# A change to a kernel

A Trainium2 kernel in raw Bass. Each change is traced through the code before it is run; then its result is given, and at the end why.

## The inputs

From the reference program:

~~~python
D_MODEL = 2048
BATCH = 1
SEQ = 256
DEPTH = 2
DEC_BATCH = 8
DEC_SEQ = 8
PAST_LEN = 2048
PAGE_SIZE = 128
N_A_LAYERS = DEPTH // 2
N_B_LAYERS = DEPTH - N_A_LAYERS
CONV_A_WIDTH = 31
FFN_CONV_WIDTH = 3
D_FF = ((8 * D_MODEL // 3 + 255) // 256) * 256
HEAD_DIM = 64
N_HEADS = D_MODEL // HEAD_DIM
N_KV_HEADS = max(1, N_HEADS // 8)
GROUP = N_HEADS // N_KV_HEADS
WINDOW = 128
BLOCK = WINDOW
DN_ALPHA = (2.0 * DEPTH) ** 0.25
DN_BETA = (8.0 * DEPTH) ** -0.25
LN_EPS = 1e-5
NEG_BIG = -1e30
kernel_name = 'yoco_conformer_swa_sink_decoder_step'
_drawn_inputs = setup_inputs
def setup_inputs(seed: int = 0) -> dict:
    key = jax.random.key(seed)
    ks = jax.random.split(key, 32)
    nrm = lambda k, shape, scale: jax.random.normal(k, shape, dtype=jnp.float32) * scale
    D, F, KVW = D_MODEL, D_FF, N_KV_HEADS * HEAD_DIM
    return {
        'x_prompt': nrm(ks[0], (BATCH, SEQ, D), 1.0),
        'x_sample': nrm(ks[1], (DEC_BATCH, DEC_SEQ, D), 1.0),
        'state_conv_a': nrm(ks[2], (N_A_LAYERS, DEC_BATCH, CONV_A_WIDTH - 1, D), 0.5),
        'state_ffn_conv': nrm(ks[3], (DEPTH, DEC_BATCH, FFN_CONV_WIDTH - 1, F), 1.0),
        'cache_k_win': nrm(ks[4], (DEC_BATCH, WINDOW, N_KV_HEADS, HEAD_DIM), 1.0),
        'cache_v_win': nrm(ks[5], (DEC_BATCH, WINDOW, N_KV_HEADS, HEAD_DIM), 1.0),
        'a_w_in': nrm(ks[6], (N_A_LAYERS, D, 2 * D), D ** -0.5),
        'a_b_in': nrm(ks[7], (N_A_LAYERS, 2 * D), 0.02),
        'a_w_dw': nrm(ks[8], (N_A_LAYERS, CONV_A_WIDTH, D), CONV_A_WIDTH ** -0.5),
        'a_b_dw': nrm(ks[9], (N_A_LAYERS, D), 0.02),
        'a_norm_g': 1.0 + nrm(ks[10], (N_A_LAYERS, D), 0.02),
        'a_norm_b': nrm(ks[11], (N_A_LAYERS, D), 0.02),
        'a_w_out': nrm(ks[12], (N_A_LAYERS, D, D), D ** -0.5 * DN_BETA),
        'a_b_out': nrm(ks[13], (N_A_LAYERS, D), 0.02),
        'w_kv': nrm(ks[14], (D, 2 * KVW), D ** -0.5),
        'b_w_q': nrm(ks[15], (N_B_LAYERS, D, N_HEADS * HEAD_DIM), D ** -0.5),
        'b_sinks': nrm(ks[16], (N_B_LAYERS, N_HEADS), 0.5),
        'b_w_o': nrm(ks[17], (N_B_LAYERS, N_HEADS * HEAD_DIM, D), (N_HEADS * HEAD_DIM) ** -0.5 * DN_BETA),
        'f_w_up': nrm(ks[18], (DEPTH, D, 2 * F), D ** -0.5),
        'f_w_dw': nrm(ks[19], (DEPTH, FFN_CONV_WIDTH, F), FFN_CONV_WIDTH ** -0.5),
        'f_b_dw': nrm(ks[20], (DEPTH, F), 0.02),
        'f_w_down': nrm(ks[21], (DEPTH, F, D), F ** -0.5 * DN_BETA),
        'ln_mix_g': 1.0 + nrm(ks[22], (DEPTH, D), 0.02),
        'ln_mix_b': nrm(ks[23], (DEPTH, D), 0.02),
        'ln_ffn_g': 1.0 + nrm(ks[24], (DEPTH, D), 0.02),
        'ln_ffn_b': nrm(ks[25], (DEPTH, D), 0.02),
    }
def setup_inputs(seed=0):
    import zlib
    import numpy as np
    out = dict(_drawn_inputs(seed))
    spreads = {}
    factors = {'a_b_dw': 5.772,
     'a_norm_g': 8.0,
     'a_norm_b': 8.0,
     'a_b_out': 3.623,
     'b_sinks': 4.59,
     'f_b_dw': 8.0}
    for name, (base, spread) in spreads.items():
        noise = np.random.default_rng([zlib.crc32(name.encode()), seed]).standard_normal(out[name].shape)
        drawn = base * np.exp(spread * noise) if base else spread * noise
        out[name] = __import__('jax').numpy.asarray(drawn.astype(out[name].dtype))
    for name, factor in factors.items():
        out[name] = (out[name] * factor).astype(out[name].dtype)
    return out
~~~

## The kernel

This version passes the check below. Parts that the changes do not touch are left out, as marked.

~~~python
from contextlib import ExitStack, nullcontext
from collections import namedtuple
import numpy as np
import concourse.bass as bass
from concourse import mybir
F32 = mybir.dt.float32
F32R = mybir.dt.float32r
ALU = mybir.AluOpType
ACT = mybir.ActivationFunctionType
AXX = mybir.AxisListType.X
P = 128
D = 2048
KD = D // P
SEQ = 256
NB, NQ = 8, 8
NS = NB * NQ
T = SEQ + NS
# ... lines 18 to 20 left out
LAYERS = 2
CW = 31
HIST = CW - 1
FW = 3
SEG = 8
NSEG = T // SEG
PSEG = SEQ // SEG
SEGW = HIST + SEG
HD = 64
NH = 32
WINDOW = 128
SKEYS = WINDOW + NQ
ALPHA = float((2.0 * LAYERS) ** 0.25)
EPS = 1e-5
QSCALE = float(HD ** -0.5)
# ... lines 36 to 40 left out
MASKED = 1e35
TX = T + 2
DEFERRED = 7
# ... lines 44 to 46 left out
GQ = KD // 2
UNITS = 2
ROUNDS = 2 * NB // UNITS
Phase = namedtuple("Phase", "name base groups kt")
def phases():
    out, base = {}, 0
    order = [("w_in", 2 * KD, 8), ("w_out", KD, 8)]
    for l in range(LAYERS):
        if l == 1:
            order += [("w_kv", 4, 8), ("w_q", KD, 8), ("w_o0", KD, 4), ("w_o1", KD, 4)]
        for h in range(2):
            order += [(f"up{l}{h}", 2 * HALF, 8), (f"down{l}{h}", KD, HALF // 2)]
    for name, groups, kt in order:
        out[name] = Phase(name, base, groups, kt)
        base += groups
    return out
PARAMS = [("b_in", (2 * KD, 1)), ("w_dw", (KD, CW)), ("b_dw", (KD, 1)), ("norm_g", (KD, 1)), ("norm_b", (KD, 1)),
# ... lines 64 to 71 stand in the diff
        n = int(np.prod(shape))
        out[name] = (at, n, shape)
        at += n
    return out, at
def trunk_kernel(nc, io):
    ph = phases()
    pcols, n_params = columns(PARAMS)
    ccols, n_consts = columns(CONSTS)
    with ExitStack() as ctx:
        def sb(name, shape, dt=F32):
            return ctx.enter_context(nc.sbuf_tensor(name, shape, dt))
        def sem(name):
            return ctx.enter_context(nc.semaphore(name))
        def bank(name):
# ... lines 86 to 99 left out
        probs_t = rows4[:, :, :].rearrange("p a b -> p (a b)")[:, 0:6 * P]
        ffn_in = sb("ffn_in", [P, KF, NB, FW - 1])
        ffn_out = sb("ffn_out", [P, KF, NB + 1, FW - 1])
        gate_s = sb("gate_s", [P, NB, FW - 1 + NQ])
        with nc.sbuf_tensor("conv_y", [P, KD, T], F32) as conv_y, \
                nc.sbuf_tensor("u_pad", [P, HIST + T], F32) as u_pad, \
                nc.sbuf_tensor("u_seg", [P, NSEG, SEGW], F32) as u_seg, \
                nc.sbuf_tensor("hist", [P, KD, NB, HIST], F32) as hist, \
# ... lines 108 to 114 stand in the diff
                nc.sbuf_tensor("qo", [P, KD, T], F32) as qo, \
                nc.sbuf_tensor("q_st", [P, 2, SEQ], F32) as q_st, \
                nc.sbuf_tensor("q_s", [P, 2, NB, 8, NQ], F32) as q_s, \
                nc.sbuf_tensor("probs", [P, 2, 3, P], F32) as probs, \
                nc.sbuf_tensor("smx", [P, 6, 6], F32) as smx, \
                nc.sbuf_tensor("mrow", [P, T], F32) as mrow:
            pass
        with nc.sbuf_tensor("behind_h", [P, DEFERRED, 2, T], F32R), \
                nc.sbuf_tensor("ux", [P, 2, KD, TX], F32R) as ux:
# ... lines 124 to 128 left out
        acc = [bank("acc0"), bank("acc1")]
        sc = [bank("sc0"), bank("sc1")]
        pt = [bank("pt0"), bank("pt1")]
        ot = bank("ot")
        st = bank("st")
# ... lines 134 to 136 left out
        def const(name):
            a, n, shape = ccols[name]
            v = consts[:, a:a + n]
            return v.rearrange("p (i t) -> p i t", t=shape[1]) if len(shape) == 2 else v
        ident, ones_mean, ones_tile = const("ident"), const("ones_mean"), const("ones_tile")
        v_t = work[:, :, :]
        probs_s = [ffn_out[:, :, :, :].rearrange("p a b c -> p (a b c)")[:, b * UNITS * SKEYS:(b + 1) * UNITS * SKEYS]
                   .rearrange("p (u k) -> p u k", u=UNITS) for b in range(2)]
        work_flat = work[:, :, :].rearrange("p a b -> p (a b)")
        s_probs_t, s_probs_tn = work_flat[:, 0:UNITS * P], work_flat[:, UNITS * P:2 * UNITS * P]
# ... lines 147 to 151 left out
        raw_loaded = [sem(f"raw_loaded{s}") for s in range(4)]
        hi_ready, lo_ready = sem("hi_ready"), sem("lo_ready")
        multiplied = sem("multiplied")
        bank_read = [sem("bank_read0"), sem("bank_read1")]
        x_loaded = [sem(f"x_loaded{b}") for b in range(NBT)]
        tables_loaded = sem("tables_loaded")
        rhs_hi_ready, rhs_ready = sem("rhs_hi_ready"), sem("rhs_ready")
        zero_ready = sem("zero_ready")
        hist_loaded, state_saved, useg_built = sem("hist_loaded"), sem("state_saved"), sem("useg_built")
        prod_ready, parts_joined = sem("prod_ready"), sem("parts_joined")
        products_summed, sum_taken = sem("products_summed"), sem("sum_taken")
        dve_taps, pool_taps, conv0_done = sem("dve_taps"), sem("pool_taps"), sem("conv0_done")
        shift_ready, shift_taken, shifted = sem("shift_ready"), sem("shift_taken"), sem("shifted")
        squared, square_added = sem("squared"), sem("square_added")
        sum_added, sq_added = sem("sum_added"), sem("sq_added")
        mean_taken = sem("mean_taken")
        mean_ready, mean_squared, moments_ready = sem("mean_ready"), sem("mean_squared"), sem("moments_ready")
        var_ready, std_ready, rstd_ready = sem("var_ready"), sem("std_ready"), sem("rstd_ready")
        centered, scaled, applied = sem("centered"), sem("scaled"), sem("applied")
        ffn_in_loaded, ffn_out_saved = sem("ffn_in_loaded"), sem("ffn_out_saved")
        gate_taken, taps_done, gelu_done = sem("gate_taken"), sem("taps_done"), sem("gelu_done")
# ... lines 173 to 178 stand in the diff
        s_scores_ready, s_scores_read, s_step = sem("s_scores_ready"), sem("s_scores_read"), sem("s_step")
        s_exp_done, s_turned, s_taken = sem("s_exp_done"), sem("s_turned"), sem("s_taken")
        s_out_ready, s_out_read = sem("s_out_ready"), sem("s_out_read")
        att_hi_ready, att_ready = sem("att_hi_ready"), sem("att_ready")
        last_applied, y_saved = sem("last_applied"), sem("y_saved")
        ux_hi_ready, ux_ready, rows_ready = sem("ux_hi_ready"), sem("ux_ready"), sem("rows_ready")
        fix_step, gate_fixed = sem("fix_step"), sem("gate_fixed")
        mid_fix, mid_scaled, mid_shifted, mid_applied = (sem(f"mid_{n}") for n in ("fix", "scaled", "shifted", "applied"))
        late_scaled, late_shifted = sem("late_scaled"), sem("late_shifted")
        late_applied, late_hi_ready, late_ready = sem("late_applied"), sem("late_hi_ready"), sem("late_ready")
# ... lines 189 to 195 left out
            return chunk(p, ip, par_, 0) + 2
        def bank_count(p, ip):
            return p.base // 2 + ip + 1
        RHS_X, RHS_CONV = 0, NBT
        ATT = [(slice(0, 2), slice(0, SEQ)), (slice(2, GQ), slice(0, SEQ)), (slice(0, GQ), slice(SEQ, T)),
# ... lines 201 to 206 stand in the diff
        def over_tiles(row, n):
            return bass.AP(row.tensor, row.offset, [row.ap[0], [0, n], [1, T]])
        order = list(ph.values())
        after = {a.name: b for a, b in zip(order, order[1:])}
        block = ctx.enter_context(nc.Block())
        @block.sync
        def _(sp):
            def load(p, ip, par_, wait=True, chunks=(0, 1)):
                for j in chunks:
# ... lines 216 to 219 left out
                    sp.dma_start(w_raw[:, slot, 0:n], io[p.name][2 * ip + par_, :, j * n:(j + 1) * n]
                                 ).then_inc(raw_loaded[slot], 16)
            for p in order:
                first = 0
                if p.base == 0:
                    def load_x(b):
                        lo, hi = BATCHES[b]
                        sp.dma_start(xr[:, lo:hi, :], io["x"][:, lo:hi, :]).then_inc(x_loaded[b], 16)
# ... lines 228 to 238 left out
                    sp.dma_start(params[:, :], io["params"]).then_inc(tables_loaded, 16)
                    sp.dma_start(consts[:, :], io["consts"]).then_inc(tables_loaded, 16)
                    sp.dma_start(hist[:, 0, :, :], io["conv_state"][:, 0]).then_inc(hist_loaded, 16)
                    load(p, 1, 1)
                    sp.dma_start(hist[:, 1:KD, :, :], io["conv_state"][:, 1:KD]).then_inc(hist_loaded, 16)
# ... lines 244 to 246 left out
            for lo, hi in BATCHES[2:]:
# ... lines 248 to 252 left out
                sp.dma_start(io["y"][:, lo:hi, :], xr[:, lo:hi, :]).then_inc(y_saved, 16)
            sp.wait_ge(y_saved, 16 * (NBT - 2))
        @block.gpsimd
        def _(pool):
            def conv_taps(i):
                for n in range(1, POOL_TAPS):
# ... lines 259 to 261 left out
                    pool.tensor_tensor(prods[:, n, :], prods[:, n, :], prods[:, n - 1, :], ALU.add
                                       ).then_inc(pool_taps, 1)
            conv_taps(0)
            pool.dma_start(ffn_in[:, :, :, :], io["ffn_state"][0]).then_inc(ffn_in_loaded, 16)
            pool.dma_start(io["kc_out"], io["k_cache"][:, NQ:WINDOW, :]).then_inc(kv_saved, 16)
            pool.dma_start(io["vc_out"], io["v_cache"][:, NQ:WINDOW, :]).then_inc(kv_saved, 16)
            with pool.Fori(1, KD - 1) as i:
                conv_taps(i)
            pool.wait_ge(h_ready, KF)
# ... lines 271 to 277 stand in the diff
            pool.dma_start(io["k_new"], k_t[:, :, :]).then_inc(kv_saved, 16)
            pool.dma_start(io["v_new"], v_t).then_inc(kv_saved, 16)
            pool.wait_ge(h_ready, 2 * KF)
            pool.dma_start(io["ffn_state_out"][1], ffn_out[:, :, :, :]).then_inc(ffn_out_saved, 16)
            pool.wait_ge(state_saved, 16 * KD)
# ... lines 283 to 285 left out
        def _(pe):
            def project_chunk(p, ip, par_, j, hi, lo, rhs_wait=None, width=T):
                slot = 2 * par_ + j
                if j == 0 and not (p.base == 0 and isinstance(ip, int) and ip == 0):
                    pe.wait_ge(bank_read[par_], bank_count(p, ip) - 1)
                pe.wait_ge(lo_ready, splits(p, ip, par_, j))
                for i in range(p.kt):
# ... lines 293 to 296 left out
                    out = acc[par_][:, 0:width]
# ... lines 298 to 300 left out
                    mm = pe.matmul(out, wl, hi[:, k, 0:width], start=False, stop=last)
                mm.then_inc(multiplied, 1)
# ... lines 303 to 305 left out
            def project_first_pair(p, hi, lo, event):
                for par_ in range(2):
                    if p.base:
                        pe.wait_ge(bank_read[par_], bank_count(p, 0) - 1)
                for b, (first, end) in enumerate(BATCHES):
                    pe.wait_ge(rhs_ready, event + b + 1)
                    for par_ in range(2):
                        for k in range(first, end):
# ... lines 314 to 321 left out
                            mm = pe.matmul(out, wl, hi[:, k, :], start=False, stop=(k == KD - 1))
                            if i == p.kt - 1:
                                n = {(0, 0): 1, (1, 0): 0, (0, 1): 2, (1, 1): 1}[(par_, j)]
                                if n:
                                    mm.then_inc(multiplied, n)
# ... lines 327 to 340 left out
            def find_shift(p, n):
                pe.wait_ge(bank_read[0], bank_count(p, 0))
                pe.matmul(st[:, 0:T], ones_tile, xr[:, 0, :], start=True, stop=True).then_inc(shift_ready, 1)
# ... lines 344 to 359 left out
            def finish_moments(p, n):
                pe.wait_ge(bank_read[1], bank_count(p, p.groups // 2 - 1))
                pe.matmul(st[:, 0:T], ones_mean, xr[:, KD - 1, :], start=False, stop=True).then_inc(mean_ready, 1)
                pe.wait_ge(squared, KD * (n + 1))
                pe.matmul(ot[:, 0:T], ones_mean, work[:, 1, :], start=False, stop=True).then_inc(moments_ready, 1)
            p = ph["w_in"]
            def add_moments(i, between=None):
                first, last = isinstance(i, int) and i == 0, isinstance(i, int) and i == KD - 1
                pe.wait_ge(shifted, i + 1)
                mm = pe.matmul(st[:, 0:T], ones_mean, conv_y[:, i, :], start=first, stop=last)
                if last:
                    mm.then_inc(mean_ready, 1)
# ... lines 372 to 374 left out
                pe.matmul(ot[:, 0:T], ones_mean, work[:, 1, :], start=first, stop=last).then_inc(
# ... lines 376 to 382 left out
            pe.matmul(pt[1][:, 0:T], ones_tile, conv_y[:, 0, :], start=True, stop=True).then_inc(shift_ready, 1)
# ... lines 384 to 390 left out
            def sum_products():
                for n in range(POOL_TAPS):
                    pe.wait_ge(prod_ready, POOL_TAPS * (KD - 1) + n + 1)
                    pe.matmul(pt[0][:, 0:T], ident, prods[:, n, :], start=(n == 0),
# ... lines 395 to 423 left out
            p = ph["w_q"]
            def turn_v():
                pe.wait_ge(bank_read[0], bank_count(ph["w_kv"], 1))
                pe.wait_ge(bank_read[1], bank_count(ph["w_kv"], 1))
                for b in range(2):
# ... lines 429 to 454 stand in the diff
                        tr = pe.transpose(pt[r][:, c * P:(c + 1) * P], probs[:, r, c, :], ident)
                tr.then_inc(probs_turned, 1)
            def weigh_values(pair, par_, a, first=False):
                t = 2 * pair + par_
# ... lines 459 to 511 stand in the diff
                if h is not None:
                    sample_scores(h)
                project_chunk(p, ip, 0, 1, xhx, xlx, width=TX)
                turn_probs(ip - 1, 1)
                weigh_values(ip - 1, 0, a1, first=isinstance(ip, int) and ip == 1)
# ... lines 517 to 521 left out
                turn_probs(ip, 0)
                weigh_values(ip - 1, 1, a1)
                if h is not None:
                    sample_values(h)
                scores(ip, 1, a2)
            project_chunk(p, 0, 0, 0, xhx, xlx, width=TX)
            turn_v()
# ... lines 529 to 535 stand in the diff
                q_pair(ip, 0, 0)
            for ip in range(KD // 4, KD // 2):
                q_pair(ip, 0 if ip == KD // 4 else 1, 1, h=ip - KD // 4)
            last = KD // 2 - 1
            p = ph["w_o0"]
            ah, al = xh[:, 0:GQ, :], xl[:, 0:GQ, :]
            pe.wait_ge(att_ready, 3)
            for g in range(KD):
# ... lines 544 to 549 left out
                if g == 1:
                    turn_probs(last, 1)
# ... lines 552 to 575 left out
        def _(act):
            def split_hi(p, ip, par_, wait=True, chunks=(0, 1)):
                for j in chunks:
                    slot, n = 2 * par_ + j, p.kt * P
                    act.wait_ge(raw_loaded[slot], 16 * bank_count(p, ip))
                    if wait:
                        act.wait_ge(multiplied, chunk(p, ip, par_, j) - 3)
                    act.copy(w_hi[:, slot, 0:n], w_raw[:, slot, 0:n]).then_inc(hi_ready, 1)
# ... lines 584 to 596 left out
            def square(n, k, src, dst):
                act.wait_ge(shifted, KD * n + k + 1)
                act.activation(dst, src, ACT.Square).then_inc(squared, 1)
            def find_std(n):
                act.wait_ge(mean_ready, n + 1)
                act.copy(shift, st[:, 0:T]).then_inc(mean_taken, 1)
# ... lines 603 to 605 left out
                act.activation(rstd, rstd, ACT.Sqrt, bias=const("eps")).then_inc(std_ready, 1)
# ... lines 607 to 615 left out
            def late_affine(l, s):
                lo, hi = LATE[s]
                act.wait_ge(late_shifted, NLATE * l + s + 1)
                for k in range(lo, hi):
                    act.activation(xr[:, k, :], xr[:, k, :], ACT.Identity, bias=par("mix_b")[:, k + KD * l, :],
                                   scale=par("mix_g")[:, k + KD * l, :]).then_inc(late_applied, 1)
                act.wait_ge(late_applied, KD * l + hi)
                act.copy(xh[:, lo:hi, :], xr[:, lo:hi, :]).then_inc(late_hi_ready, 1)
            def norm(n, src, fn, g, b, l, nxt, rhs):
# ... lines 625 to 628 left out
                for bt, (lo, hi) in enumerate(BATCHES):
# ... lines 630 to 632 left out
                    for k in range(lo, hi):
                        act.activation(src[:, k, :], src[:, k, :], fn, bias=par(b)[:, k + KD * l, :],
                                       scale=par(g)[:, k + KD * l, :]).then_inc(applied, 1)
                    if rhs is not None:
                        act.wait_ge(applied, KD * m + hi)
                        act.copy(xh[:, lo:hi, :], src[:, lo:hi, :]).then_inc(rhs_hi_ready, 1)
# ... lines 639 to 641 left out
            for bt, (lo, hi) in enumerate(BATCHES):
                act.wait_ge(x_loaded[bt], 16)
                act.copy(xh[:, lo:hi, :], xr[:, lo:hi, :]).then_inc(rhs_hi_ready, 1)
# ... lines 645 to 659 left out
            def glu(i, end, first=False):
                act.wait_ge(multiplied, group_done(p, i, 0))
                act.activation(work[:, 0, :], acc[0][:, 0:T], ACT.Sigmoid, bias=par("b_in")[:, i + KD, :]
                               ).then_inc(bank_read[0], 1)
# ... lines 664 to 666 left out
                act.wait_ge(bank_read[1], bank_count(p, i))
# ... lines 668 to 702 left out
            act.copy(prods[:, POOL_TAPS - 1, :], pt[0][:, 0:T]).then_inc(sum_taken, 1)
# ... lines 704 to 710 left out
            def residual(p, n):
# ... lines 712 to 728 left out
                def body(ip, end):
# ... lines 730 to 736 left out
                    else:
# ... lines 738 to 740 left out
                        act.wait_ge(bank_read[1], bank_count(p, ip))
# ... lines 742 to 750 left out
            def ffn(l):
# ... lines 752 to 757 left out
                for h in range(2):
                    p = ph[f"up{l}{h}"]
                    def body(i, end, early=False, fixed=False):
# ... lines 761 to 769 left out
                        act.activation(work[:, 0, :], acc[0][:, 0:T], ACT.Identity, bias=par("f_b_dw")[:, tile, :],
                                       scale=taps[:, 2:3])
# ... lines 772 to 776 left out
                        act.wait_ge(bank_read[0], bank_count(p, i))
                        act.activation(work[:, 0, :], work[:, 0, :], ACT.Gelu).then_inc(gelu_done, 1)
                        act.wait_ge(bank_read[1], bank_count(p, i))
                        act.copy(hh[:, i, :], work[:, 1, :]).then_inc(h_hi_ready, 1)
# ... lines 781 to 793 left out
            def mid_affine(s):
                lo, hi = MID[s]
                act.wait_ge(mid_shifted, s + 1)
                for k in range(lo, hi):
                    act.activation(xr[:, k, :], xr[:, k, :], ACT.Identity, bias=par("ffn_b")[:, k, :],
                                   scale=par("ffn_g")[:, k, :]).then_inc(mid_applied, 1)
# ... lines 800 to 806 left out
            p = ph["w_q"]
            def take_probs(pair, par_):
                t = 2 * pair + par_
# ... lines 810 to 812 left out
                act.copy(probs_t[:, 0:3 * P], pt[0][:, 0:3 * P])
                act.copy(probs_t[:, 3 * P:6 * P], pt[1][:, 0:3 * P]).then_inc(probs_taken, 1)
            def exponentials(pair, par_, a):
                t = 2 * pair + par_
# ... lines 817 to 825 left out
            def sample_exponentials(h):
                a = s_units(h)[0]
                act.wait_ge(s_step, 6 * h + 2)
                for u in range(UNITS):
                    act.activation(probs_s[h % 2][:, u, :], probs_s[h % 2][:, u, :], ACT.Exp, bias=s_negmax[:, u:u + 1],
                                   accum_out=s_rowsum[:, u:u + 1])
                act.activation(s_sinkexp, s_negmax, ACT.Exp, bias=par("sinks_s")[:, a, :]).then_inc(s_exp_done, 1)
            def sample_take_probs(h):
                act.wait_ge(s_turned, h + 1)
                if h == 0:
                    act.wait_ge(kv_saved, 64)
# ... lines 837 to 843 stand in the diff
            def q_pair(ip, a, h=None, end=False):
                nxt = (after[p.name], 0) if end else (p, ip + 1)
                if h is not None:
                    sample_exponentials(h)
                split_hi(*nxt, 0)
# ... lines 849 to 852 left out
                if end:
                    act.wait_ge(multiplied, chunk(p, ip, 1, 0) + 1)
                    act.wait_ge(out_read, GQ)
                    att_hi(0)
                    att_hi(1)
                split_hi(*nxt, 1)
                take_probs(ip, 0)
                if end:
                    act.wait_ge(s_out_read, NB)
                    att_hi(2)
# ... lines 863 to 873 stand in the diff
            with act.Fori(1, KD // 4) as ip:
                q_pair(ip, 0)
            for ip in range(KD // 4, KD // 2):
                q_pair(ip, 1, h=ip - KD // 4, end=(ip == KD // 2 - 1))
            last = KD // 2 - 1
            p = ph["w_o0"]
            for g in range(KD):
# ... lines 881 to 897 left out
                if g == 11:
                    act.wait_ge(s_out_read, 2 * NB)
# ... lines 900 to 905 left out
            norm(4, xr, ACT.Identity, "ffn_g", "ffn_b", 1, None, None)
        @block.vector
        def _(dve):
# ... lines 909 to 932 left out
            def find_rstd(n):
                dve.wait_ge(moments_ready, n + 1)
                dve.wait_ge(mean_squared, n + 1)
                dve.tensor_tensor(rstd, ot[:, 0:T], work[:, 0, :], ALU.subtract).then_inc(var_ready, 1)
# ... lines 937 to 942 left out
            def unscaled_lo(n, k):
                hi, lo, name, l = unscaled[n]
                dve.wait_ge(ux_hi_ready, (KD + 2) * (n - 1) + 2 + k + 1)
                dve.scalar_tensor_tensor(lo[:, k, 0:T], xr[:, k, :], par(name + "_g")[:, k + KD * l, :],
                                         hi[:, k, 0:T].bitcast(F32), ALU.mult, ALU.subtract).then_inc(ux_ready, 1)
# ... lines 948 to 965 left out
            def fix_gate(l, i):
# ... lines 967 to 969 left out
                dve.tensor_tensor(work[:, 1, :], acc[0][:, 0:T], rstd, ALU.mult).then_inc(fix_step, 1)
# ... lines 971 to 976 left out
            def fix_value(l, i):
                steps = 4 * (DEFERRED * l + i)
                dve.tensor_tensor(work[:, 1, :], acc[1][:, 0:T], rstd, ALU.mult).then_inc(fix_step, 1)
# ... lines 980 to 983 left out
            def norm(n, src, nxt, rhs):
# ... lines 985 to 993 left out
                dve.tensor_tensor(rstd, ot[:, 0:T], work[:, 0, :], ALU.subtract).then_inc(var_ready, 1)
# ... lines 995 to 999 left out
                def scale(bt):
                    lo, hi = BATCHES[bt]
                    dve.wait_ge(centered, NBT * m + bt + 1)
                    dve.tensor_tensor(src[:, lo:hi, :], src[:, lo:hi, :], over_tiles(rstd, hi - lo),
                                      ALU.mult).then_inc(scaled, 1)
# ... lines 1005 to 1019 left out
                if rhs is None:
                    lo, hi = BATCHES[-1]
                    dve.wait_ge(scaled, NBT * (m + 1))
                    for k in range(lo, hi):
                        at = k + KD * (LAYERS - 1)
# ... lines 1025 to 1045 left out
            def conv_taps(i, first=False):
# ... lines 1047 to 1059 left out
                for tap in range(2, DVE_TAPS):
                    dst = sums[tap % 2]
# ... lines 1062 to 1101 left out
            def residual(p, scale, n, side_by_side=True):
# ... lines 1103 to 1125 left out
                def body(ip, end):
                    for par_ in range(2):
# ... lines 1128 to 1149 left out
                        dve.tensor_tensor(acc_sq, acc_sq, work[:, 1, :], ALU.add).then_inc(sq_added, 1)
# ... lines 1151 to 1165 left out
            def ffn(l, n_norm, rhs):
# ... lines 1167 to 1170 left out
                for h in range(2):
                    p = ph[f"up{l}{h}"]
                    def body(i, end, early=False, fixed=False):
# ... lines 1174 to 1183 left out
                        dve.scalar_tensor_tensor(gy[:, 1:SEQ], acc[0][:, 0:SEQ - 1], taps[:, 1:2], gy[:, 1:SEQ],
                                                 ALU.mult, ALU.add).then_inc(taps_done, 1)
                        dve.scalar_tensor_tensor(gy_s, gate_s[:, :, 1:1 + NQ], taps[:, 1:2], gy_s,
                                                 ALU.mult, ALU.add).then_inc(taps_done, 1)
                        dve.wait_ge(taps_done, 3 * tile + 1)
                        dve.scalar_tensor_tensor(gy[:, 2:SEQ], acc[0][:, 0:SEQ - 2], taps[:, 0:1], gy[:, 2:SEQ],
                                                 ALU.mult, ALU.add).then_inc(taps_done, 1)
                        dve.wait_ge(taps_done, 3 * tile + 2)
                        dve.scalar_tensor_tensor(gy_s, gate_s[:, :, 0:NQ], taps[:, 0:1], gy_s,
                                                 ALU.mult, ALU.add).then_inc(bank_read[0], 1)
# ... lines 1194 to 1200 left out
                        if fixed:
                            dve.scalar_tensor_tensor(work[:, 1, :], acc[1][:, 0:T], acc[1][:, T + 1:T + 2], gy,
                                                     ALU.add, ALU.mult).then_inc(bank_read[1], 1)
                        else:
                            dve.tensor_tensor(work[:, 1, :], gy, acc[1][:, 0:T], ALU.mult).then_inc(bank_read[1], 1)
# ... lines 1206 to 1223 left out
            def fix_bank(par_, steps):
                dve.tensor_tensor(acc[par_][:, 0:T], acc[par_][:, 0:T], rstd, ALU.mult).then_inc(mid_fix, 1)
                dve.wait_ge(mid_fix, steps + 1)
                dve.scalar_tensor_tensor(acc[par_][:, 0:T], mrow[:, :], acc[par_][:, T:T + 1], acc[par_][:, 0:T],
                                         ALU.mult, ALU.add).then_inc(mid_fix, 1)
# ... lines 1229 to 1236 left out
            for ip, dst in enumerate([k_t, v_t]):
                for par_ in range(2):
                    dve.wait_ge(multiplied, group_done(p, ip, par_))
                    fix_bank(par_, 2 * (2 * ip + par_))
                    dve.tensor_scalar(dst[:, par_, :], acc[par_][:, 0:T], acc[par_][:, T + 1:T + 2], None, ALU.add
                                      ).then_inc(bank_read[par_], 1)
# ... lines 1243 to 1246 left out
            def softmax_max(pair, par_, a):
# ... lines 1248 to 1250 left out
                dist = const("dist").rearrange("p a b -> p (a b)")
                for r in range(2):
                    dve.wait_ge(scores_ready, 2 * t + r + 1)
                    dve.scalar_tensor_tensor(probs[:, r, :, :].rearrange("p a b -> p (a b)"), dist,
                                             const("negslope")[:, 8 * a + 8 * r + t, :], sc[r][:, 0:3 * P],
                                             ALU.mult, ALU.add).then_inc(scores_read, 1)
# ... lines 1257 to 1263 left out
                for r in range(2):
                    dve.tensor_scalar(negmax[:, 2 * r:2 * r + 2], rm[:, r, 0:2], par("sinks")[:, 8 * a + 8 * r + t, :],
                                      -1.0, ALU.max, ALU.mult).then_inc(softmax_step, 1)
            def softmax_divide(pair, par_):
                t = 2 * pair + par_
                dve.wait_ge(exp_done, t + 1)
                dve.tensor_tensor(denom, rowsum, sinkexp, ALU.add).then_inc(softmax_step, 1)
# ... lines 1271 to 1273 left out
                for r in range(2):
                    dve.tensor_scalar(probs[:, r, 0, :], probs[:, r, 0, :], rdenom[:, 2 * r:2 * r + 1], None,
                                      ALU.mult).then_inc(softmax_step, 1)
                    dve.tensor_scalar(probs[:, r, 1:3, :], probs[:, r, 1:3, :], rdenom[:, 2 * r + 1:2 * r + 2], None,
                                      ALU.mult).then_inc(softmax_step, 1)
            def take_out(pair, par_):
                t = 2 * pair + par_
                dve.wait_ge(out_ready, t + 1)
                dve.tensor_copy(qo[:, t, 0:SEQ], ot[:, 0:SEQ]).then_inc(out_read, 1)
            def take_q(ip, par_, a):
# ... lines 1284 to 1290 stand in the diff
            def sample_max(h):
                a = s_units(h)[0]
                pr = probs_s[h % 2]
                if h == 0:
                    dve.wait_ge(ffn_out_saved, 16)
                elif h > 1:
# ... lines 1297 to 1303 stand in the diff
                dve.tensor_reduce(s_negmax, pr, AXX, ALU.max).then_inc(s_step, 1)
                dve.wait_ge(s_step, 6 * h + 1)
                dve.tensor_scalar(s_negmax, s_negmax, par("sinks_s")[:, a, :], -1.0, ALU.max, ALU.mult
                                  ).then_inc(s_step, 1)
            def sample_divide(h):
                pr = probs_s[h % 2]
                dve.wait_ge(s_exp_done, h + 1)
                dve.tensor_tensor(s_denom, s_rowsum, s_sinkexp, ALU.add).then_inc(s_step, 1)
                dve.wait_ge(s_step, 6 * h + 3)
                dve.reciprocal(s_rdenom, s_denom).then_inc(s_step, 1)
                dve.wait_ge(s_step, 6 * h + 4)
                for u in range(UNITS):
                    dve.tensor_scalar(pr[:, u, :], pr[:, u, :], s_rdenom[:, u:u + 1], None, ALU.mult
                                      ).then_inc(s_step, 1)
# ... lines 1318 to 1327 stand in the diff
                dve.tensor_tensor(xl[:, tiles, cols], qo[:, tiles, cols], xh[:, tiles, cols], ALU.subtract
                                  ).then_inc(att_ready, 1)
            def q_pair(ip, a, h=None, end=False, start=False):
                nxt = (after[p.name], 0) if end else (p, ip + 1)
                if h is not None:
# ... lines 1333 to 1397 left out
_OUT = {
    "y": (P, KD, T),
    "conv_state_out": (P, KD, NB + 1, HIST),
    "ffn_state_out": (LAYERS, P, KF, NB + 1, FW - 1),
    "k_new": (P, 2, T),
    "v_new": (P, 2, T),
    "kc_out": (NB, WINDOW - NQ, 4 * HD),
    "vc_out": (NB, WINDOW - NQ, 4 * HD),
# ... lines 1406 to 1409 left out
def _feature_tiles(v):
    v = v.reshape(v.shape[:-1] + (v.shape[-1] // P, P))
    return np.moveaxis(np.moveaxis(v, -1, 0), -1, 1)
def _pack(table, values):
    cols = []
    for name, shape in table:
        v = np.asarray(values[name], np.float32)
        cols.append(np.broadcast_to(v, (P,) + v.shape[1:]).reshape(P, -1))
    return np.concatenate(cols, axis=1)
def _constants():
    row = np.arange(P, dtype=np.float32)[:, None]
    col = np.arange(P, dtype=np.float32)[None, :]
    own = np.where(row >= col, row - col, MASKED)
    before = np.where(col >= row, WINDOW + row - col, MASKED)
# ... lines 1424 to 1435 stand in the diff
    import concourse.bacc as _bacc
    from concourse.bass_utils import run_bass_kernel_spmd as _run
    a = {k: np.asarray(v) for k, v in inputs.items()}
    tokens = np.concatenate([a["x_prompt"].reshape(SEQ, D), a["x_sample"].reshape(NS, D)])
    wq = a["b_w_q"][0].reshape(D, 2, 2, 8, HD).transpose(0, 1, 3, 2, 4).reshape(D, D)
    wo = a["b_w_o"][0].reshape(2, 2, 8, HD, D).transpose(0, 2, 1, 3, 4).reshape(D, D)
# ... lines 1442 to 1445 left out
    arrays["w_kv"], arrays["w_q"] = _stream(a["w_kv"]), _stream(wq)
    arrays["w_o0"], arrays["w_o1"] = _stream(wo[:D // 2]), _stream(wo[D // 2:])
    for l in range(LAYERS):
        up = _stream(a["f_w_up"][l]).reshape(2, KF, P, D)
        for h in range(2):
            part = slice(h * HALF, (h + 1) * HALF)
# ... lines 1452 to 1454 left out
    arrays["ffn_state"] = np.stack([_feature_tiles(s) for s in a["state_ffn_conv"]])
    kc = a["cache_k_win"].reshape(NB, WINDOW, 2, P)
    arrays["k_cache_t"] = kc.transpose(3, 2, 0, 1)
    arrays["k_cache"] = a["cache_k_win"].reshape(NB, WINDOW, 4 * HD)
    arrays["v_cache"] = a["cache_v_win"].reshape(NB, WINDOW, 4 * HD)
    def per_layer(v):
        v = np.stack([_feature_tiles(x) for x in v], axis=1)
        return v.reshape(P, -1, 1)
    sinks = a["b_sinks"][0]
    arrays["params"] = _pack(PARAMS, {
# ... lines 1465 to 1467 left out
        "f_w_dw": np.concatenate([_feature_tiles(x) for x in a["f_w_dw"]], axis=1),
# ... lines 1469 to 1475 left out
    io, feed = {}, {}
    for name, v in arrays.items():
        v = np.ascontiguousarray(v)
        feed[f"in_{name}"] = v
        io[name] = nc.dram_tensor(f"in_{name}", v.shape, F32, kind="ExternalInput").ap()
    for name, shape in _OUT.items():
        io[name] = nc.dram_tensor(f"out_{name}", shape, F32, kind="ExternalOutput").ap()
# ... lines 1483 to 1491 left out
    new = [tokens_of(o["k_new"]), tokens_of(o["v_new"])]
# ... lines 1493 to 1497 left out
~~~

## The check

Each version is built for the chip and then run in the instruction-level simulator with its race detector on. The run must end, and the outputs must be finite and agree with the reference within bounds. A version can fail by a data race, a semaphore race, a deadlock, NaN or inf, wrong values, a read of memory that it has not written, or a refusal by the build. The simulator fills memory that was never written with NaN and refuses most reads of bytes that still belong to an earlier tile.

## Change 1, to the kernel above

~~~diff
--- before.py
+++ after.py
@@ -64,8 +64,8 @@
           ("b_out", (KD, 1)), ("f_w_dw", (LAYERS * KF, FW)), ("f_b_dw", (LAYERS * KF, 1)),
           ("mix_g", (LAYERS * KD, 1)), ("mix_b", (LAYERS * KD, 1)), ("ffn_g", (LAYERS * KD, 1)),
           ("ffn_b", (LAYERS * KD, 1)), ("sinks", (NH, 1)), ("sinks_s", (2, 1))]
-CONSTS = [("ident", (P,)), ("ones_mean", (P,)), ("ones_tile", (P,)), ("dist", (3, P)), ("dist_s", (SKEYS,)),
-          ("negslope", (NH, 1)), ("negslope_s", (2, 1)), ("eps", (1,))]
+CONSTS = [("ident", (P,)), ("ones_mean", (P,)), ("ones_tile", (P,)), ("dist", (3, P)), ("dist_s", (SKEYS + WINDOW,)),
+          ("negslope", (NH, 1)), ("negslope_s", (2, 1)), ("eps", (1,)), ("own_rows", (UNITS,))]
 def columns(table):
     at, out = 0, {}
     for name, shape in table:
@@ -108,7 +108,7 @@
                 nc.sbuf_tensor("prods", [P, POOL_TAPS, T], F32) as prods:
             pass
         with nc.sbuf_tensor("k_t", [P, 2, T], F32) as k_t, \
-                nc.sbuf_tensor("kc_t", [P, 2, NB, WINDOW], F32) as kc_t, \
+                nc.sbuf_tensor("kc_t", [P, 2, NB, SKEYS], F32) as kc_t, \
                 nc.sbuf_tensor("v_c", [P, NB, 4 * HD], F32) as v_c, \
                 nc.sbuf_tensor("v_p", [P, 2, 4 * HD], F32) as v_p, \
                 nc.sbuf_tensor("v_n", [P, NB, 4 * HD], F32) as v_n, \
@@ -173,6 +173,7 @@
         h_hi_ready, h_ready = sem("h_hi_ready"), sem("h_ready")
         cache_loaded, kv_saved = sem("cache_loaded"), sem("kv_saved")
         v_transposed, v_taken = sem("v_transposed"), sem("v_taken")
+        new_keys_placed, q_ready = sem("new_keys_placed"), sem("q_ready")
         scores_ready, scores_read, softmax_step = sem("scores_ready"), sem("scores_read"), sem("softmax_step")
         exp_done, probs_turned, probs_taken = sem("exp_done"), sem("probs_turned"), sem("probs_taken")
         out_ready, out_read = sem("out_ready"), sem("out_read")
@@ -201,6 +202,12 @@
                (slice(GQ, KD), slice(0, T))]
         def s_bank(h):
             return sc[0] if h > ROUNDS // 2 and h % 2 else st
+        def cached(u):
+            return slice(NQ * u, NQ * u + WINDOW)
+        def new_keys(u):
+            return slice(WINDOW * (1 - u), WINDOW * (1 - u) + NQ)
+        def own(v):
+            return v.rearrange("p a (i u) k -> p a i u k", u=UNITS)
         def s_units(h):
             a, first = h // (ROUNDS // 2), UNITS * (h % (ROUNDS // 2))
             return a, [first + u for u in range(UNITS)]
@@ -271,7 +278,9 @@
             pool.dma_start(io["ffn_state_out"][0], ffn_out[:, :, :, :]).then_inc(ffn_out_saved, 16)
             pool.dma_start(ffn_in[:, :, :, :], io["ffn_state"][1]).then_inc(ffn_in_loaded, 16)
             pool.wait_ge(multiplied, 2 * ph["w_kv"].base)
-            pool.dma_start(kc_t[:, :, :, :], io["k_cache_t"]).then_inc(cache_loaded, 16)
+            for u in range(UNITS):
+                pool.dma_start(own(kc_t[:, :, :, :])[:, :, :, u, cached(u)], own(io["k_cache_t"])[:, :, :, u, :]
+                               ).then_inc(cache_loaded, 16)
             pool.dma_start(v_c[:, :, :], io["v_cache"].rearrange("n k c -> k n c")).then_inc(cache_loaded, 16)
             pool.wait_ge(bank_read[0], bank_count(ph["w_kv"], 1))
             pool.wait_ge(bank_read[1], bank_count(ph["w_kv"], 1))
@@ -429,26 +438,27 @@
                     for a in range(2):
                         pe.transpose(pt[0][:, b * 256 + a * P:b * 256 + (a + 1) * P],
                                      v_t[:, a, b * P:(b + 1) * P], ident)
-                for n in range(NB):
-                    dst = [sc[0], sc[1], pt[1], ot][n // 2]
+                rows = UNITS * NQ
+                for m in range(NB // UNITS):
+                    dst, at = [pt[1], ot][m // 2], (m % 2) * 256
                     for a in range(2):
-                        tr = pe.transpose(dst[0:NQ, (n % 2) * 256 + a * P:(n % 2) * 256 + (a + 1) * P],
-                                          v_t[:, a, SEQ + n * NQ:SEQ + (n + 1) * NQ], ident)
+                        tr = pe.transpose(dst[0:rows, at + a * P:at + (a + 1) * P],
+                                          v_t[:, a, SEQ + m * rows:SEQ + (m + 1) * rows], ident)
                 tr.then_inc(v_transposed, 1)
             def scores(pair, par_, a, first=False):
                 t = 2 * pair + par_
-                pe.wait_ge(bank_read[par_], bank_count(p, pair))
-                if first:
-                    pe.wait_ge(v_taken, 1)
-                else:
+                pe.wait_ge(q_ready, t + 1)
+                if not first:
                     pe.wait_ge(scores_read, 2 * t)
                 for r in range(2):
                     rows = slice(HD * r, HD * r + HD)
                     pe.matmul(sc[r][:, 0:P], q_st[rows, par_, 0:P], k_t[rows, a, 0:P], start=True, stop=True)
                     pe.matmul(sc[r][:, P:3 * P], q_st[rows, par_, P:2 * P], k_t[rows, a, 0:2 * P],
                               start=True, stop=True).then_inc(scores_ready, 1)
-            def turn_probs(pair, par_):
+            def turn_probs(pair, par_, first=False):
                 t = 2 * pair + par_
+                if first:
+                    pe.wait_ge(v_taken, 1)
                 pe.wait_ge(softmax_step, 10 * t + 10)
                 for r in range(2):
                     for c in range(3):
@@ -459,53 +469,51 @@
                 pe.wait_ge(probs_taken, t + 1)
                 if not first:
                     pe.wait_ge(out_read, t)
+                rows = [slice(HD * r, HD * r + HD) for r in range(2)]
+                head = [slice((2 * a + r) * HD, (2 * a + r + 1) * HD) for r in range(2)]
                 for r in range(2):
-                    rows, head = slice(HD * r, HD * r + HD), slice((2 * a + r) * HD, (2 * a + r + 1) * HD)
-                    pr = [probs_t[:, (3 * r + c) * P:(3 * r + c + 1) * P] for c in range(3)]
-                    pe.matmul(ot[rows, 0:P], v_p[:, 0, head], pr[0], start=True, stop=True)
-                    pe.matmul(ot[rows, P:2 * P], v_p[:, 0, head], pr[1], start=True, stop=False)
-                    mm = pe.matmul(ot[rows, P:2 * P], v_p[:, 1, head], pr[2], start=False, stop=True)
+                    pe.matmul(ot[rows[r], 0:2 * P], v_p[:, 0, head[r]], probs_t[:, 3 * r * P:(3 * r + 2) * P],
+                              start=True, stop=False)
+                for r in range(2):
+                    mm = pe.matmul(ot[rows[r], P:2 * P], v_p[:, 1, head[r]], probs_t[:, (3 * r + 2) * P:(3 * r + 3) * P],
+                                   start=False, stop=True)
                 mm.then_inc(out_ready, 1)
             def sample_scores(h):
                 a, batch = s_units(h)
                 bank = s_bank(h)
+                if h % (ROUNDS // 2) == 0:
+                    for par_ in range(2):
+                        pe.wait_ge(bank_read[par_], bank_count(ph["w_q"], (a + 1) * KD // 4 - 1))
                 if h == 0:
-                    pe.wait_ge(cache_loaded, 32)
+                    pe.wait_ge(cache_loaded, 48)
+                    pe.wait_ge(new_keys_placed, UNITS)
                 if h == GQ // 2 + 1:
                     pe.wait_ge(scores_read, 2 * KD)
                 elif h:
                     pe.wait_ge(s_out_read, UNITS * (h if h <= GQ // 2 else h - 1))
                 for u, n in enumerate(batch):
-                    new = slice(SEQ + n * NQ, SEQ + (n + 1) * NQ)
                     for half in range(2):
                         rows = slice(HD * half, HD * half + HD)
                         q = q_s[rows, a, n, :, :].rearrange("p g q -> p (g q)")
-                        pe.matmul(bank[rows, u * SKEYS:u * SKEYS + WINDOW], q, kc_t[rows, a, n, :],
-                                  start=True, stop=True)
-                        mm = pe.matmul(bank[rows, u * SKEYS + WINDOW:(u + 1) * SKEYS], q, k_t[rows, a, new],
+                        mm = pe.matmul(bank[rows, u * SKEYS:(u + 1) * SKEYS], q, kc_t[rows, a, n, :],
                                        start=True, stop=True)
                 mm.then_inc(s_scores_ready, 1)
             def sample_turn(h):
                 bank = s_bank(h)
                 pe.wait_ge(s_step, 6 * h + 6)
                 for u in range(UNITS):
-                    pe.transpose(bank[:, u * P:(u + 1) * P], probs_s[h % 2][:, u, 0:WINDOW], ident)
-                    tr = pe.transpose(bank[0:NQ, (UNITS + u) * P:(UNITS + u + 1) * P],
-                                      probs_s[h % 2][:, u, WINDOW:SKEYS], ident)
-                tr.then_inc(s_turned, 1)
+                    pe.transpose(bank[:, u * P:(u + 1) * P], probs_s[h % 2][:, u, cached(u)], ident)
+                both = probs_s[h % 2].rearrange("p u k -> p (u k)")[:, WINDOW:WINDOW + UNITS * NQ]
+                pe.transpose(bank[0:UNITS * NQ, UNITS * P:(UNITS + 1) * P], both, ident).then_inc(s_turned, 1)
             def sample_values(h):
                 a, batch = s_units(h)
                 bank = s_bank(h)
                 pe.wait_ge(s_taken, h + 1)
+                heads, new = slice(2 * a * HD, 2 * (a + 1) * HD), slice(0, UNITS * NQ)
                 for u, n in enumerate(batch):
-                    for half in range(2):
-                        rows = slice(HD * half, HD * half + HD)
-                        head = slice((2 * a + half) * HD, (2 * a + half + 1) * HD)
-                        cols = slice(u * P + HD * half, u * P + HD * half + HD)
-                        pe.matmul(bank[rows, u * HD:(u + 1) * HD], v_c[:, n, head], s_probs_t[:, cols],
-                                  start=True, stop=False)
-                        mm = pe.matmul(bank[rows, u * HD:(u + 1) * HD], v_n[0:NQ, n, head], s_probs_tn[0:NQ, cols],
-                                       start=False, stop=True)
+                    out = bank[:, u * P:(u + 1) * P]
+                    pe.matmul(out, v_c[:, n, heads], s_probs_t[:, u * P:(u + 1) * P], start=True, stop=False)
+                    mm = pe.matmul(out, v_n[new, n, heads], s_probs_tn[new, 0:P], start=False, stop=True)
                 mm.then_inc(s_out_ready, 1)
             def q_pair(ip, a1, a2, h=None):
                 project_chunk(p, ip, 0, 0, xhx, xlx, width=TX)
@@ -529,7 +537,7 @@
             project_chunk(p, 0, 0, 1, xhx, xlx, width=TX)
             scores(0, 0, 0, first=True)
             project_group(p, 0, 1, xhx, xlx, width=TX)
-            turn_probs(0, 0)
+            turn_probs(0, 0, first=True)
             scores(0, 1, 0)
             q_pair(1, 0, 0)
             with pe.Fori(2, KD // 4) as ip:
@@ -837,7 +845,8 @@
                 else:
                     act.wait_ge(s_out_ready, h)
                 act.copy(s_probs_t, s_bank(h)[:, 0:UNITS * P])
-                act.copy(s_probs_tn[0:NQ, :], s_bank(h)[0:NQ, UNITS * P:2 * UNITS * P]).then_inc(s_taken, 1)
+                new = slice(0, UNITS * NQ)
+                act.copy(s_probs_tn[new, 0:P], s_bank(h)[new, UNITS * P:(UNITS + 1) * P]).then_inc(s_taken, 1)
             def att_hi(b):
                 tiles, cols = ATT[b]
                 act.copy(xh[:, tiles, cols], qo[:, tiles, cols]).then_inc(att_hi_ready, 1)
@@ -863,11 +872,19 @@
                 exponentials(ip, 1, a)
             act.wait_ge(v_transposed, 1)
             act.copy(v_p[:, :, :], pt[0][:, :].rearrange("p (b c) -> p b c", b=2))
-            for n2, src in enumerate([sc[0], sc[1], pt[1], ot]):
-                cp = act.copy(v_n[0:NQ, 2 * n2:2 * n2 + 2, :], src[0:NQ, :].rearrange("p (b c) -> p b c", b=2))
+            new = slice(0, UNITS * NQ)
+            own_n = v_n[:, :, :].rearrange("p (d i u) c -> p d i u c", i=2, u=UNITS)
+            for d, src in enumerate([pt[1], ot]):
+                for u in range(UNITS):
+                    cp = act.activation(own_n[new, d, :, u, :], src[new, :].rearrange("p (i c) -> p i c", i=2),
+                                        ACT.Identity, scale=const("own_rows")[new, u:u + 1])
             cp.then_inc(v_taken, 1)
             split_hi(p, 1, 0)
             exponentials(0, 0, 0)
+            for u in range(UNITS):
+                act.copy(own(kc_t[:, :, :, :])[:, :, :, u, new_keys(u)],
+                         own(k_t[:, :, SEQ:T].rearrange("p a (n q) -> p a n q", q=NQ))[:, :, :, u, :]
+                         ).then_inc(new_keys_placed, 1)
             split_hi(p, 1, 1)
             take_probs(0, 0)
             exponentials(0, 1, 0)
@@ -1284,7 +1301,8 @@
                 dve.wait_ge(multiplied, group_done(p, ip, par_))
                 fix_bank(par_, 2 * (4 + 2 * ip + par_))
                 c2 = acc[par_][:, T + 1:T + 2]
-                dve.tensor_scalar(q_st[:, par_, :], acc[par_][:, 0:SEQ], c2, QSCALE, ALU.add, ALU.mult)
+                dve.tensor_scalar(q_st[:, par_, :], acc[par_][:, 0:SEQ], c2, QSCALE, ALU.add, ALU.mult
+                                  ).then_inc(q_ready, 1)
                 dve.tensor_scalar(q_s[:, a, :, 2 * ip + par_ - 8 * a, :],
                                   acc[par_][:, SEQ:T].rearrange("p (n q) -> p n q", q=NQ), c2, QSCALE,
                                   ALU.add, ALU.mult).then_inc(bank_read[par_], 1)
@@ -1297,7 +1315,8 @@
                     dve.wait_ge(s_turned, h - 1)
                 dve.wait_ge(s_scores_ready, h + 1)
                 for u in range(UNITS):
-                    dve.scalar_tensor_tensor(pr[:, u, :], const("dist_s"), const("negslope_s")[:, a, :],
+                    dve.scalar_tensor_tensor(pr[:, u, :], const("dist_s")[:, u * WINDOW:u * WINDOW + SKEYS],
+                                             const("negslope_s")[:, a, :],
                                              s_bank(h)[:, u * SKEYS:(u + 1) * SKEYS], ALU.mult, ALU.add
                                              ).then_inc(s_scores_read, 1)
                 dve.wait_ge(s_scores_read, UNITS * (h + 1))
@@ -1318,10 +1337,14 @@
             def sample_take_out(h):
                 a, batch = s_units(h)
                 dve.wait_ge(s_out_ready, h + 1)
-                for u, n in enumerate(batch):
-                    dve.tensor_copy(qo[:, GQ * a:GQ * (a + 1), SEQ + n * NQ:SEQ + (n + 1) * NQ],
-                                    s_bank(h)[:, u * HD:(u + 1) * HD].rearrange("p (t q) -> p t q", q=NQ)
-                                    ).then_inc(s_out_read, 1)
+                for half in range(2):
+                    rows = slice(HD * half, HD * half + HD)
+                    for u, n in enumerate(batch):
+                        at = u * P + HD * half
+                        cp = dve.tensor_copy(qo[rows, GQ * a:GQ * (a + 1), SEQ + n * NQ:SEQ + (n + 1) * NQ],
+                                             s_bank(h)[rows, at:at + HD].rearrange("p (t q) -> p t q", q=NQ))
+                        if half == 1:
+                            cp.then_inc(s_out_read, 1)
             def att_lo(b):
                 tiles, cols = ATT[b]
                 dve.wait_ge(att_hi_ready, b + 1)
@@ -1424,12 +1447,14 @@
     q = (np.arange(P) % NQ).astype(np.float32)[:, None]
     key = np.arange(SKEYS, dtype=np.float32)[None, :]
     d = WINDOW + q - key
+    dist_s = np.where((d >= 0) & (d <= WINDOW), d, MASKED)
     slopes = np.float32(2.0) ** (np.float32(-8.0) * np.arange(1, NH + 1, dtype=np.float32) / np.float32(NH))
     return {
         "ident": np.eye(P), "ones_mean": np.full((P, P), 1.0 / D),
         "ones_tile": np.full((P, P), 1.0 / P), "dist": np.stack([own, before, own], axis=1),
-        "dist_s": np.where((d >= 0) & (d <= WINDOW), d, MASKED),
+        "dist_s": np.concatenate([dist_s, dist_s[:, 0:WINDOW]], axis=1),
         "eps": np.full((P, 1), EPS), "negslope": -slopes[None, :, None],
+        "own_rows": (np.arange(P)[:, None] // NQ == np.arange(UNITS)[None, :]),
         "negslope_s": -np.repeat(slopes.reshape(2, 2 * 8), NQ, axis=1).T[:, :, None],
     }
 def kernel(**inputs):
~~~

### Trace

1. The hunks in order.
- `CONSTS`: `dist_s` grows from 136 to 264 columns; `own_rows` adds 2.
- `kc_t` rows grow from 128 to 136 keys.
- New semaphores `new_keys_placed`, `q_ready`; helpers `cached`, `new_keys`, `own`.
- Pool: the key cache is loaded by two DMAs instead of one.
- `turn_v`: new values transposed in pairs, into `pt[1]` and `ot` only.
- `scores` waits on `q_ready`; the `v_taken` wait moves to the first `turn_probs`.
- `weigh_values`: merged matmuls in `ot`.
- `sample_scores`, `sample_turn`, `sample_values`: one key matmul, one shared transpose, 128-row outputs.
- ACT: narrower `s_probs_tn`, masked `v_n`, new keys copied into `kc_t`.
- DVE: `q_ready` increment, shifted distance table, four output copies.
- Host: the two tables.

2. Key layout. For u=0, `cached` is 0:128 and `new_keys` is 128:136. For u=1, they are 8:136 and 0:8. Both fill 136 without overlap. The distance slice for u=0 is 0:136. For u=1 it is 128:264, namely distances for keys 128..135 followed by 0..127. Column 264 is exactly the declared width, and the order matches u=1's scores.

3. Who fills `kc_t`? `own` splits n into (i,u) with shape [P,2,4,2,k]. Each DMA moves [P,2,4,128] on both sides. ACT copies [P,2,4,8] for u=0 and u=1, so all eight samples receive 128+8 keys. Cache DMAs give 3*16=48, and PE waits for 48. ACT gives two increments, and PE waits for `UNITS`=2. The first sample matmul therefore sees both writers complete.

4. Is `k_t` complete when ACT copies it? ACT first passes `v_transposed`. PE issued that after waiting for both banks at `bank_count(w_kv,1)`, which follow the `k_t` writes of ip=0. The earlier tenants of `kc_t` matter too: the pool DMA waits for all multiplications before `w_kv`, and the ACT write is later still by the PE chain. Each ACT operand has a partition dim and three free dims, in SBUF. Closed.

5. New values. m=0..3 gives `dst` pt[1], pt[1], ot, ot and `at` 0,256,0,256. Source columns are 256+16m to 256+16m+16. ACT reads [16,2,256] with d=m//2 and i=m%2, so `own_n[d,i,u]` is sample 2m+u. `own_rows` is 1 at partitions 0-7 for u=0 and 8-15 for u=1. Every one of the 512 source columns was written on those 16 partitions. The scale is a [16,1] SBUF pointer inside `consts`, filled by the same consts DMA as the other tables.

6. Can PE overwrite pt[0], pt[1] or ot early? `turn_probs(0, 0, first=True)` waits for `v_taken`. The first `weigh_values` comes later and waits for `probs_taken`. `scores(0,0)` writes sc[0] and sc[1], which `turn_v` no longer uses. ACT reaches `v_taken` without needing scores, so the relocated wait creates no cycle.

7. `q_ready`. `take_q` runs for t=0,1,2..15, and the wait is t+1: 1 at t=0, 8 at t=7, 16 at t=15. It is attached to the `q_st` write itself. The acc bank still belongs to DVE until `bank_read`, and `project_chunk` waits for that before reuse. The next overwrite of `q_st[par]` follows `multiplied` from a later PE instruction; the Trainium skill's tensor-engine page says matmuls complete in order, so the older score reads have ended.

8. Does the loss of `bank_read` in `scores` expose `q_s`? At h=0, a=0, the wait names pair (1)*4-1=3, covering tiles 0..7. Rounds 1..3 use the same half. At h=4, a=1, the wait names pair 7. That value equals `bank_count(w_o0,0)-1`, already demanded of `bank_read[0]` when the next projection begins. DVE can reach `take_q` for those pairs from multiplications that precede both waits in PE order. Both sections are complete before use.

9. `weigh_values`. `probs_t` tiles 3r and 3r+1 are adjacent; `v_p[:,0]` multiplies both, giving block 0 and the first part of block 1. Tile 3r+2 with `v_p[:,1]` then adds to 128:256. Does r=1's start destroy r=0's open sum? r=0 occupies partitions 0-63 and r=1 64-127. The Trainium skill's PSUM page clears written bits by bank and written quadrants only, so r=0's bits remain. It also says `last_mm` has no effect on hardware, so on the chip columns 0:128 lack no operation.

10. `sample_scores` outputs columns 0:136 and 136:272, each half on its own 64 partitions, K=64. The `both` slice is flat columns 128:144: u=0's 128:136 and u=1's 0:8. The turned tile has u=0 keys on partitions 0-7 and u=1 keys on 8-15, in bank columns 256:384. The cached transposes occupy 0:256. ACT takes exactly 256 columns and the 16x128 tile.

11. `sample_values`. Each u produces 128 dims by 128 queries at u*128. The contraction of 16 new rows uses masked `v_n`, so the other sample contributes zero. The u=0 group finishes before u=1 starts, and u=1's clearing of bits leaves its data. Diagonal blocks are half rows with columns u*128+64*half; `sample_take_out` reads precisely those and writes the same partitions of `qo`. Off-diagonal blocks are never read.

12. `s_out_read` still rises by 2 per round: only half 1 increments, u=0 then u=1. After four rounds it is 8=NB, after eight 16. The half 0 copies stand ahead in DVE's queue, which the skill's PSUM page calls strict FIFO; the second half 1 increment follows all four copies. For h=1 PE waits for 2, for h=4 it waits for 8. No reader is released before the final copy of the round.

13. `s_probs_tn` keeps its old address, 256 onward of `work_flat`. ACT waits for `kv_saved` 64 at h=0 and `s_out_ready` h later, covering the DMA reader of `v_t` and PE's previous operands.

14. Space grows 512 B in `kc_t` and 520 B in `consts` per partition; the total cannot be formed from the printed declarations. The attention buffers after `kc_t` shift by 512 B; their left-out views do not permit a full alias check.

15. The riskiest new access is the interleaved accumulation in `ot`, closed by the separate quadrants; next is `q_s` after the weakened score wait, closed by the explicit `bank_read` waits at h=0 and h=4. No printed line leads to a failure. The forecast is a pass, with residual risk in hidden buffer aliases.

Verdict before the run: it passes the check (chance of passing: 86 in 100).

### Result

The version passed the check. It also gave the right result on a Trainium2 chip.

## Why change 1 passed

A near version failed with a data race:

~~~text
RaceCondition: Single-core race (core 0)
READ(q_s) without proper synchronization with prior op WRITE(q_s) which is DVE instruction #1372, but this READ is only synchronized with DVE instructions through #1371.
Prior Instruction I-10323 : DVE TensorScalarPtr out=[dt.float32@q_s_set:R[DVE_tmp_10321][[1024, 128], [64, 8], [1, 8]]] in=[dt.float32@acc1_set+256:[[512, 128], [1, 64]], dt.float32@acc1_set+321:[[512, 128], [1, 1]], 0.125] op0=AluOpType.add reverse0=False op1=AluOpType.mult reverse1=False apply_transpose=False is_tensor_scalar_addr=False is_scalar_tensor_tensor=False is_tensor_tensor_scan=False negate_second_output=False  update:S[bank_read1]++1
[cut]
~~~

From that version to this one:

~~~diff
--- before.py
+++ after.py
@@ -482,4 +482,7 @@
                 a, batch = s_units(h)
                 bank = s_bank(h)
+                if h % (ROUNDS // 2) == 0:
+                    for par_ in range(2):
+                        pe.wait_ge(bank_read[par_], bank_count(ph["w_q"], (a + 1) * KD // 4 - 1))
                 if h == 0:
                     pe.wait_ge(cache_loaded, 48)
~~~

Moving `scores` from `bank_read` to `q_ready` was the easiest place to break this change. In `take_q`, DVE writes `q_st` with `q_ready`, then writes `q_s` with `bank_read[par_]`. `q_ready` therefore covers only the first write.

In the last `q_pair` before round 0, `scores(3, 1)` waits for `q_ready` 8. At pair 4, `project_chunk(p, ip, 0, 0, ...)` waits, of the two `bank_read` semaphores, only for `bank_read[0]`, and `sample_scores(0)` comes before the parity 1 projection. The line that closes the gap is `pe.wait_ge(bank_read[par_], bank_count(ph["w_q"], (a + 1) * KD // 4 - 1))`. It names pair 3 at h=0 and pair 7 at h=4, for both parities.

The near version lacks exactly that wait. Its message names an unsynchronized read of `q_s` against DVE #1372, I-10323, which reads `acc1_set` and updates `bank_read1`. The read is synchronized only through #1371, likely the `q_st` write. The reader is likely the sample score matmul, and the write likely tile 7, since the message prints neither.

The deciding rule comes from the code and the message: a wait on a compute instruction's increment covers that instruction and the compute that came before it on its engine, not the next write. Before the change, `scores` waited on `bank_read`, which covered `q_s` too.

The trace in hindsight. The forecast was right. Step 8 decided it: it asked whether losing `bank_read` in `scores` exposes `q_s`, and closed it with the explicit wait at pairs 3 and 7. Recounted: KD is 16, giving 3 and 7, and pair 7's value does equal `bank_count(w_o0,0)-1`.



Step 15 ranked the `ot` accumulation above this wait; the near run shows the wait is load-bearing. Step 14 left space and hidden aliases open because declarations are left out; the pass settles the fit and found no alias fault. The chip's right result agrees with the quadrant argument in step 9.

To carry over. When a wait moves to a semaphore incremented by an earlier write on the same engine, list every buffer written between the new increment and the old one, and find the wait that each later reader of those buffers still has, for each bank parity.
